# A change to a kernel

A Trainium2 kernel in raw Bass. Each change is traced through the code before it is run; then its result is given, and at the end why.

## The inputs

From the reference program:

~~~python
D_MODEL = 1024
BATCH = 1
SEQ = 512
DEPTH = 2
DEC_BATCH = 8
DEC_SEQ = 8
PAST_LEN = 256
PAGE_SIZE = 128
EPS = 1e-6
DN_HEADS = 4
DN_HEAD_DIM = 128
DN_WIDTH = DN_HEADS * DN_HEAD_DIM
CONV_WIDTH = 4
DN_CHUNK = 64
SWA_GROUPS = ((128, 1), (512, 4), (2048, 16))
N_SWA_GROUPS = len(SWA_GROUPS)
SWA_HEADS = 4
SWA_HEAD_DIM = 64
SWA_WIDTH = N_SWA_GROUPS * SWA_HEADS * SWA_HEAD_DIM
SWA_OUT = SWA_HEADS * SWA_HEAD_DIM
SWA_BLOCK = 128
ROPE_THETA = 10000.0
POOL_WINDOWS = (2, 4, 8, 16)
N_POOL_GROUPS = len(POOL_WINDOWS)
POOL_GROUP = 384
POOL_WIDTH = N_POOL_GROUPS * POOL_GROUP
POOL_BUF = max(POOL_WINDOWS) - 1
N_BRANCH = 3
IN_SIZES = (3 * DN_WIDTH, DN_WIDTH, DN_HEADS, DN_HEADS, 3 * SWA_WIDTH, POOL_WIDTH, N_BRANCH * D_MODEL)
IN_COLS = sum(IN_SIZES)
PEER_KEYS = 128
PEER_EXPERTS = PEER_KEYS * PEER_KEYS
PEER_HEADS = 8
PEER_TOPK = 16
PEER_DKEY = 256
PEER_BLOCK = 128
kernel_name = "hybrid_deltanet_dilated_pool_peer_step"
~~~

The reference program's inputs, by name, type and shape:

~~~text
x_prompt: float32 [1, 512, 1024]
x_sample: float32 [8, 8, 1024]
state_delta: float32 [2, 8, 4, 128, 128]
state_conv: float32 [2, 8, 3, 1536]
cache_win0: float32 [2, 8, 128, 2, 4, 64]
cache_win1: float32 [2, 8, 256, 2, 4, 64]
cache_win2: float32 [2, 8, 256, 2, 4, 64]
state_pool: float32 [2, 8, 15, 1536]
norm_mix: float32 [2, 1024]
w_in: float32 [2, 1024, 8968]
conv_w: float32 [2, 4, 1536]
a_log: float32 [2, 4]
dt_bias: float32 [2, 4]
dn_norm: float32 [2, 128]
w_pool: float32 [2, 4, 384, 384]
pool_scale: float32 [2, 1536]
w_branch: float32 [2, 2304, 1024]
w_out: float32 [2, 1024, 1024]
norm_ffn: float32 [2, 1024]
peer_query: float32 [2, 1024, 2048]
peer_subkeys: float32 [2, 2, 128, 128]
peer_up: float32 [2, 16384, 1024]
peer_down: float32 [2, 16384, 1024]
norm_final: float32 [1024]
~~~

## The kernel

This version passes the check below. Parts that the changes do not touch are left out, as marked.

~~~python
import itertools
import math
import numpy as np
from contextlib import ExitStack
import concourse.bass as bass
from concourse import mybir
F32 = mybir.dt.float32
U32 = mybir.dt.uint32
ALU = mybir.AluOpType
ACT = mybir.ActivationFunctionType
AX = mybir.AxisListType
D = 1024
DEPTH = 2
SEQ, NB, NT = 512, 8, 8
# ... lines 15 to 20 left out
SLOTS, SD = 4, 64
# ... lines 22 to 30 left out
KEYS, PH, TOPK = 128, 8, 16
EXPERTS = KEYS * KEYS
NQ = PH * 2
P = 128
TILES = 5
KT = D // P
NS = NB * NT
TOK = SEQ + NS
# ... lines 39 to 45 left out
def cols(n):
    return slice(n * P, n * P + ROWS[n])
# ... lines 48 to 103 left out
        self.loaded = make("loaded")
# ... lines 105 to 115 left out
        self.pe_c = make("pe_c")
        self.pe_d = make("pe_d")
        self.pe_e = make("pe_e")
        self.act_a = make("act_a")
        self.act_b = make("act_b")
        self.act_c = make("act_c")
        self.act_d = make("act_d")
        self.act_e = make("act_e")
# ... lines 124 to 135 left out
        self.normed = make("normed")
        self.turned = make("turned")
# ... lines 138 to 155 left out
        self.out_sum = experts("out_sum")
        self.x_added = experts("x_added")
        self.hT_a = experts("hT_a")
        self.hT_b = experts("hT_b")
        self.scored0 = experts("scored0")
# ... lines 161 to 179 left out
        self.pool_stored = keep("pool_stored")
# ... lines 181 to 190 left out
AT_MIX, AT_LATE, AT_WORK = 0, 8192, 16384
# ... lines 192 to 217 left out
def ident(g, rows=P):
    return table(g, "ident", rows)[:, 0:rows]
# ... lines 220 to 224 left out
    g.turn = 1 - g.turn
    g.s = g.sets[g.turn]
def clear_other_set(pool, g):
    for first, last in g.runs[1 - g.turn]:
        pool.sem_clear(range(first, last + 1))
def clear_single(pool, runs):
    for first, last in runs:
# ... lines 232 to 303 left out
        last = nc.tensor.matmul(part_b(g, u), weights(k), rhs(k)[:, HALF:TOK], start=k == 0, stop=k == nk - 1)
# ... lines 305 to 313 left out
def load_slabs(sp, g, ring, sources, ahead=0):
# ... lines 315 to 331 left out
def delta_stage(nc, g, t, o, l, slab):
# ... lines 333 to 338 left out
    ring = inner("ring", [P, 2, 4096])
# ... lines 340 to 506 left out
def delta_chunks(nc, g, t, o, l, zT, cc, vecs, ab, heads, gb, sb, slab):
# ... lines 508 to 513 left out
    qT = lambda n, h: cc[:, h, cols(n)]
# ... lines 515 to 530 left out
    turn = lambda unit: units.index(unit) % 2 if units.index(unit) >= wide else 0
# ... lines 532 to 540 left out
    with nc.Block() as block:
        @block.tensor
        def _(pe):
# ... lines 544 to 607 left out
            for k, step in enumerate(steps):
# ... lines 609 to 612 left out
                if k == TILES + 1:
                    pe.wait_ge(s.banks_read, TILES)
                    pe.wait_ge(s.act_c, TILES)
# ... lines 616 to 624 left out
        def _(act):
# ... lines 626 to 631 left out
            for u in range(BY_DVE, 2 * TILES):
                act.wait_ge(s.pe_e, u + 1)
                nc.scalar.copy(rows_from(u), g.ps[0:ROWS[u // 2], u % 2, :]).then_inc(s.act_e, 1)
            for k, step in enumerate(steps):
                if k < TILES:
# ... lines 637 to 642 left out
                    nc.scalar.activation(egr[:, (n % 2) * 512:(n % 2) * 512 + H * r].rearrange("p (h c) -> p h c", h=H),
                                         bank(2, P, r), ACT.Exp).then_inc(s.act_c, 1)
                for n, j in step:
                    if j:
# ... lines 647 to 649 left out
                        nc.scalar.copy(heads_of(mid, n), bank(mid_bank((n, j)), ROWS[n], ROWS[n])).then_inc(s.act_a, 1)
        @block.vector
        def _(dve):
# ... lines 653 to 659 left out
            for u in range(BY_DVE):
                dve.wait_ge(s.pe_e, u + 1)
# ... lines 662 to 677 left out
            def products(n):
                r = ROWS[n]
                dve.wait_ge(s.act_d, 2 * n + 2)
                dve.wait_ge(s.pe_d, n + 1)
# ... lines 682 to 685 left out
                dve.wait_ge(s.act_c, n + 1)
# ... lines 687 to 693 left out
                nc.vector.tensor_tensor(cc[:, 0:H, cols(n)], cc[:, 0:H, cols(n)], e, ALU.mult).then_inc(s.dve_c, 1)
# ... lines 695 to 763 left out
    with nc.Block() as block:
        @block.sync
        def _(sp):
            for h in range(H):
                sp.dma_start(st[:, h], layer(t["state_delta"], l)[:, h].rearrange("b d e -> d b e")).then_inc(s.loaded, 16)
# ... lines 769 to 775 left out
        def _(pe):
            def carried(n):
                pe.wait_ge(s.dve_b, n)
                pe.wait_ge(s.act_a, n + 1)
# ... lines 780 to 787 left out
            def states(n):
# ... lines 789 to 794 left out
                last.then_inc(s.pe_c, 1)
            def outputs(n):
                if n == 1:
                    pe.wait_ge(s.act_a, 4)
                if n >= 2:
                    pe.wait_ge(s.normed, n - 1)
# ... lines 801 to 805 left out
                last.then_inc(s.pe_d, 1)
            def turns(n):
                pe.wait_ge(s.normed, n + 1)
                if n:
                    pe.wait_ge(s.out_done, n)
                else:
                    pe.wait_ge(s.act_a, 5)
                for h in range(H):
                    last = nc.tensor.transpose(g.ps[:, 0, h * P:(h + 1) * P], rows_out[:, n % 2, h * HD:(h + 1) * HD], ident(g))
                last.then_inc(s.turned, 1)
# ... lines 816 to 822 left out
            def sample_carried():
                pe.wait_ge(s.loaded, 64)
                pe.wait_ge(s.act_a, 5)
# ... lines 826 to 846 left out
            def sample_squares():
                pe.wait_ge(s.act_c, 1)
                pe.wait_ge(s.dve_d, 3)
                nc.tensor.matmul(g.ps[:, 2, 0:H * NS], g.ones[:], sq, start=True, stop=True).then_inc(s.pe_e, 1)
# ... lines 851 to 858 left out
            for n in range(TILES):
# ... lines 860 to 867 left out
                if n >= 2:
                    pe.wait_ge(s.act_a, n - 1)
# ... lines 870 to 921 left out
        def _(act):
            link = Link(act, s.link_act)
            def turned_w(n):
                act.wait_ge(s.summed, n + 1)
                r = ROWS[n]
                nc.scalar.mul(wT[:, n * 512:n * 512 + H * r], g.ps[:, n % 2, 0:H * r], -1.0).then_inc(s.act_a, 1)
            def squares(n):
                act.wait_ge(s.pe_d, n + 1)
# ... lines 930 to 942 left out
            for half in range(2):
                nc.scalar.copy(carried_rows[:, half], g.ps[:, sample_bank[half], :]).then_inc(s.act_b, 1)
# ... lines 945 to 947 left out
            for half in range(2):
                nc.scalar.copy(query_rows[:, half], g.ps[:, sample_bank[half], :]).then_inc(s.act_b, 1)
            act.wait_ge(s.pe_b, 3)
            nc.scalar.copy(sample_new, bank(6, NS, HD)).then_inc(s.act_b, 1)
# ... lines 952 to 954 left out
            nc.scalar.activation(sq, g.ps[:, 7, 0:H * NS], ACT.Square).then_inc(s.act_c, 1)
# ... lines 956 to 960 left out
        def _(dve):
            link = Link(dve, s.link_dve)
            def new_values(n):
                dve.wait_ge(s.x_sum, n)
                dve.wait_ge(s.u_copied, n + 1)
                if n >= 3:
                    dve.wait_ge(s.pe_d, n - 1)
                nc.vector.tensor_tensor(vnew[:, n % 2], u_rows[:, n], bank(2, P, HD), ALU.add).then_inc(s.dve_d, 1)
            def next_state(n):
                dve.wait_ge(s.pe_c, n + 1)
                if n:
                    dve.wait_ge(s.pe_d, n)
# ... lines 973 to 987 left out
            def scaled(n):
                dve.wait_ge(s.rooted, n + 1)
                if n >= 2:
                    dve.wait_ge(s.turned, n - 1)
                nc.vector.tensor_tensor(rows_out[:, n % 2].rearrange("p (h e) -> p h e", h=H), bank(out_bank(n), P, HD),
                                        bc(mean[:, n], 2, HD), ALU.mult).then_inc(s.normed, 1)
            def gated(n):
                dve.wait_ge(s.turned, n + 1)
# ... lines 996 to 1021 left out
            dve.wait_ge(s.act_c, 1)
            nc.vector.tensor_tensor(g.oa[:, :, cols(4)], bank(7, P, NS), z_of(4), ALU.mult).then_inc(s.link_dve, 1)
# ... lines 1024 to 1029 left out
            dve.wait_ge(s.pe_e, 1)
# ... lines 1031 to 1045 left out
class Gates:
# ... lines 1047 to 1050 left out
        self.ring, self.out = sb("gate_ring", [P, GATE_RING, KT, P]), sb("gate_out", [P, GATE_OUT, TOK])
    def load(self, eng, i):
        j, b = divmod(i, 3)
        c = C_G + b * D + j * P
        eng.dma_start(self.ring[:, i % GATE_RING], self.w[:, :, c:c + P]).then_inc(self.g.s.gate_weights[i % GATE_RING], 16)
# ... lines 1056 to 1071 left out
    def copy(self, act, v, bank=7):
        g, s = self.g, self.g.s
        i, at = v // 2, v % 2 * HALF
        if v % 2 == 0 and (self.l or i >= GATE_OUT):
            act.wait_ge(s.gate_stored[i % GATE_OUT], 16 * (self.l * (GATE_UNITS // GATE_OUT) + i // GATE_OUT))
        act.wait_ge(s.gate_sum, self.l * 2 * GATE_UNITS + v + 1)
        self.nc.scalar.copy(self.out[:, i % GATE_OUT, at:at + HALF], g.ps[:, bank, 0:HALF]).then_inc(s.gate_copied, 1)
# ... lines 1079 to 1083 left out
def window_stage(nc, g, t, o, l, slots, slab):
    late, sb = g.space(AT_LATE), g.space(AT_WORK)
# ... lines 1086 to 1088 left out
    turned = sb.above()
# ... lines 1090 to 1099 left out
WB = 384
# ... lines 1101 to 1113 left out
def window_in(nc, g, t, o, l, slab, vals, vals_s, qkT, qkT_s, gates, sb):
    s = g.s
    ring = (slab, sb("ring", [P, KT, WB]))
# ... lines 1117 to 1122 left out
    turned = lambda n: qkT[:, :, cols(n)] if n < 4 else qkT_s
    with nc.Block() as block:
        @block.sync
        def _(sp):
            for i in range(1, 6):
                if i >= 2:
                    sp.wait_ge(s.slab_free, i - 1)
                sp.dma_start(ring[i % 2][:], window_slab(t, l, i)).then_inc((s.slab0, s.slab1)[i % 2], 16)
# ... lines 1131 to 1148 left out
        def _(pe):
            for i in range(6):
# ... lines 1151 to 1155 left out
                for n in range(TILES):
# ... lines 1157 to 1168 left out
                    if i == 5:
                        pe.wait_ge(s.dve_a, 2 * n + 2)
                        for j in range(3):
                            v = 3 * n + j
                            if v >= 4:
                                pe.wait_ge(s.act_c, v - 3)
# ... lines 1175 to 1183 left out
        def _(act):
            for i in range(6):
                for n in range(TILES):
# ... lines 1187 to 1189 left out
                    if n < 4:
                        nc.scalar.copy(dst, g.ps[0:r, u % 4, 0:WB]).then_inc(s.act_b, 1)
                    else:
                        nc.scalar.copy(dst[:, 0:WB // 2], g.ps[0:NS, u % 4, 0:WB // 2]).then_inc(s.link_act, 1)
                        nc.scalar.copy(dst[:, WB // 2:WB], g.ps[NS:P, u % 4, 0:WB // 2]).then_inc(s.act_b, 1)
                    if i == 5 and n == 0:
                        act.wait_ge(s.delta_stored, DELTA_STORES * (l + 1))
                    for j in range(3 if i == 5 else 0):
                        v = 3 * n + j
                        act.wait_ge(s.pe_b, v + 1)
                        nc.scalar.copy(turned(n)[:, 4 * j:4 * j + 4, :],
                                       g.ps[:, 4 + v % 4, :].rearrange("p (k c) -> p k c", k=4)[:, :, 0:ROWS[n]]).then_inc(s.act_c, 1)
# ... lines 1202 to 1214 left out
def window_prompt(nc, g, o, l, vals, vals_s, qkT, gates, caches, sb):
# ... lines 1216 to 1219 left out
    qT = lambda n, i, h: qkT[(h % 2) * SD:(h % 2 + 1) * SD, 2 * i + h // 2, cols(n)]
# ... lines 1221 to 1231 left out
    place = lambda a, i: (4, a * 256) if i == 0 else (2 * a + i - 1, 0)
# ... lines 1233 to 1244 left out
    with nc.Block() as block:
# ... lines 1246 to 1258 left out
        def _(pe):
            def scores(v):
# ... lines 1261 to 1264 left out
                for a, k in ((0, 0), (1, 1), (0, 1), (1, 2), (0, 2), (1, 0)):
                    i, m0, m = seg[k][0:3]
                    bank, at = place(a, i)
                    if (a, k) == (1, 0):
                        pe.wait_ge(s.pe_d, v + 1)
                    last = nc.tensor.matmul(g.ps[:, bank, at:at + m * P], qT(n, i, h0 + a), kTt(m0, m0 + m, i, h0 + a), start=True, stop=True)
                    if (a, k) == (0, 0):
                        last.then_inc(s.pe_d, 1)
                last.then_inc(s.pe_a, 1)
            def turn(u, q):
                m = min(4, len(tiles_of(units[u][0])) - 4 * q)
                if m <= 0:
                    return
                bank_free(pe, "quad", u, q)
                for j in range(4 * q, 4 * q + m):
                    last = nc.tensor.transpose(g.ps[:, shared_bank("quad", u, q), (j - 4 * q) * P:(j - 4 * q + 1) * P], sc[:, u % 2, j * P:(j + 1) * P], ident(g))
                last.then_inc(s.pe_b, 1)
# ... lines 1282 to 1295 left out
            def values(v):
# ... lines 1297 to 1305 left out
                last.then_inc(s.pe_c, 1)
# ... lines 1307 to 1310 left out
        def _(act):
            quad = 0
            def exps(u):
# ... lines 1314 to 1316 left out
                nc.scalar.activation(sc[:, u % 2, 0:w], sc[:, u % 2, 0:w], ACT.Exp, bias=stat[:, u % 2, 1:2], scale=SD ** -0.5,
                                     accum_out=stat[:, u % 2, 2:3]).then_inc(s.act_a, 1)
            exps(0)
            for u in range(len(units)):
# ... lines 1321 to 1324 left out
                if u >= 2:
                    act.wait_ge(s.pe_c, u // 2)
# ... lines 1327 to 1341 left out
        def _(dve):
# ... lines 1343 to 1358 left out
            def last(v):
                n, h0 = units[2 * v]
                dve.wait_ge(s.pe_c, v + 1)
                nc.vector.tensor_copy(g.ob[:, h0 // 2, cols(n)], g.ps[:, shared_bank("values", v, 0), 0:P]).then_inc(s.dve_c, 1)
            first(0)
            for u in range(len(units)):
                w = segments(units[u][0])[1]
                dve.wait_ge(s.act_a, u + 1)
# ... lines 1367 to 1384 left out
        self.keys = sb("kc", [P, KEY_RING, 5, 256])
# ... lines 1386 to 1399 left out
def window_samples(nc, g, t, l, vals_s, qkT_s, gates, caches, turned, low, high, slots):
# ... lines 1401 to 1411 left out
    with nc.Block() as block:
# ... lines 1413 to 1426 left out
        def _(pe):
            def keys(q):
                if q >= 2:
                    pe.wait_ge((s.act_a, s.dve_a)[q % 2], (q - 2) // 2 + 1)
                for e in range(4 * q, 4 * q + 4):
                    b, (j, pair) = e // 10, divmod(e % 10, 2)
                    if b >= KEY_RING and (e % 10 == 0 or e == 4 * q):
                        pe.wait_ge(key_rows[b % KEY_RING], 48 * (b // KEY_RING))
                    last = nc.tensor.transpose(g.ps[:, q % 2, (e % 4) * P:(e % 4 + 1) * P],
                                               caches.keys[:, b % KEY_RING, j, pair * P:(pair + 1) * P], ident(g))
                last.then_inc(s.pe_a, 1)
            def gate(i):
                gates.project(pe, first_gate + i, gate_bank(i), 1 if gate_bank(i - 1) != gate_bank(i) and i > 9 else 0)
            def scores(u):
                half, pair = S_UNITS[u]
                bank = score_bank(u)
                if pair == 0:
                    pe.wait_ge(s.act_a, 5 * (half + 1))
# ... lines 1445 to 1447 left out
                if u >= 2:
                    pe.wait_ge(s.act_c, u - 1)
# ... lines 1450 to 1461 left out
            def turn(u):
                half = S_UNITS[u][0]
                bank, own = score_bank(u), slice(half * S_OWN, (half + 1) * S_OWN)
                pe.wait_ge(s.dve_d, u + 1)
                for j in range(5):
                    nc.tensor.transpose(g.ps[:, bank + j // 4, (j % 4) * P:(j % 4 + 1) * P], sc[u % 2][:, j * P:(j + 1) * P], ident(g))
                for i in range(3):
                    last = nc.tensor.matmul(g.ps[own, bank + 1, (1 + i) * P:(2 + i) * P],
                                            sc[u % 2][:, S_CACHED + i * S_OWN:S_CACHED + (i + 1) * S_OWN], ident(g), start=True, stop=True)
                last.then_inc(s.pe_d, 1)
            def values(u):
                half, pair = S_UNITS[u]
                own = slice(half * S_OWN, (half + 1) * S_OWN)
                pe.wait_ge(s.act_c, u + 1)
# ... lines 1476 to 1487 left out
                last.then_inc(s.pe_e, 1)
# ... lines 1489 to 1526 left out
        def _(act):
            def keys(q):
                act.wait_ge(s.pe_a, q + 1)
                if q == 10:
                    act.wait_ge(s.pe_b, 2)
                nc.scalar.copy(key_group(q), g.ps[:, 0, :].rearrange("p (k c) -> p k c", k=4)).then_inc(s.act_a, 1)
# ... lines 1533 to 1538 left out
            def turned(u):
                act.wait_ge(s.pe_d, u + 1)
                if u >= 2:
                    act.wait_ge(s.pe_e, u - 1)
                nc.scalar.copy(pT[:, u % 2, 0:4], g.ps[:, score_bank(u), :].rearrange("p (k c) -> p k c", k=4)).then_inc(s.act_c, 1)
# ... lines 1544 to 1572 left out
        def _(dve):
            link = Link(dve, s.link_dve)
            def keys(q):
                dve.wait_ge(s.pe_a, q + 1)
                if q == 11:
                    dve.wait_ge(s.pe_b, 2)
                nc.vector.tensor_copy(key_group(q), g.ps[:, 1, :].rearrange("p (k c) -> p k c", k=4)).then_inc(s.dve_a, 1)
            def first(u):
                bank = score_bank(u)
                dve.wait_ge(s.pe_b, u + 1)
                if u >= 2:
                    dve.wait_ge(s.pe_d, u - 1)
# ... lines 1585 to 1594 left out
            def turned(u):
                half, bank = S_UNITS[u][0], score_bank(u) + 1
                own = slice(half * S_OWN, (half + 1) * S_OWN)
                dve.wait_ge(s.pe_d, u + 1)
                if u >= 2:
                    dve.wait_ge(s.pe_e, u - 1)
                nc.vector.tensor_copy(pT[:, u % 2, 4], g.ps[:, bank, 0:P]).then_inc(s.link_dve, 1)
                link.n += 1
                nc.vector.tensor_copy(pT[own, u % 2, 5:8], g.ps[own, bank, P:4 * P].rearrange("p (k c) -> p k c", k=3)).then_inc(s.dve_c, 1)
                dve.wait_ge(s.link_dve, link.n)
            def out(u):
                half, pair = S_UNITS[u]
                at = SEQ + half * S_OWN
                dve.wait_ge(s.pe_e, u + 1)
# ... lines 1609 to 1657 left out
def pool_stage(nc, g, t, o, l, oc, slots, merge, gates):
# ... lines 1659 to 1674 left out
    with nc.Block() as block:
        @block.sync
        def _(sp):
            sp.dma_start(old[:], layer(t["state_pool"], l).rearrange("b j c -> (b j) c")).then_inc(s.loaded, 16)
# ... lines 1679 to 1681 left out
            sp.dma_start(pool_s[:, 0:PBUF - NT], layer(t["state_pool"], l)[:, NT:PBUF]).then_inc(s.pool_stored, 16)
            sp.wait_ge(s.slab_free, 1)
            sp.dma_start(pool_slab(slots, 2), pool_weights(t, l, 2)).then_inc(s.slab1, 16)
            sp.wait_ge(s.pe_d, 6)
# ... lines 1686 to 1690 left out
            sp.wait_ge(s.pe_d, 12)
# ... lines 1692 to 1696 left out
        def _(pool):
# ... lines 1698 to 1704 left out
            for k in range(G):
                i = k % 2
                pool.wait_ge(s.dve_a, 6 * k + 6)
                if k >= 2:
                    pool.wait_ge(s.pe_c, k - 1)
# ... lines 1710 to 1713 left out
        def _(pe):
            def old_rows(k):
                gi = group(k)
                if k == 0:
                    pe.wait_ge(s.loaded, 16)
                elif k == 1:
                    pe.wait_ge(s.dve_b, 1)
                else:
                    pe.wait_ge(s.act_c, k - 1)
                for c in range(3):
                    last = nc.tensor.transpose(g.ps[:, 7, c * 120:(c + 1) * 120], old[:, (3 * gi + c) * P:(3 * gi + c + 1) * P],
                                               ident(g, 120))
                last.then_inc(s.pe_b, 1)
            def tails(k):
                pe.wait_ge(s.pool_a, 2 * k + 2)
                pe.wait_ge(s.dve_b, min(k + 2, G))
                for c in range(3):
                    last = nc.tensor.transpose(g.ps[0:PBUF + NS, 7, c * P:(c + 1) * P], tail[:, k % 2, c, :], ident(g))
                last.then_inc(s.pe_c, 1)
            def maps(k):
                pe.wait_ge(maps_in[k % 2], 16 * (k // 2 + 1))
                pe.wait_ge(s.dve_c, 3 * k + 3)
                for c in range(3):
                    for a in range(2):
# ... lines 1738 to 1743 left out
                        last.then_inc(s.pe_d, 1)
            def raw(p):
# ... lines 1746 to 1751 left out
                if p >= 2:
                    pe.wait_ge(s.act_a, p - 1)
                    pe.wait_ge(s.dve_a, 2 * (p - 1))
                for k in range(KT):
                    weights = w[:, k, (u % 4) * P:(u % 4 + 1) * P]
                    nc.tensor.matmul(bank_a(p), weights, g.hT[:, k, 0:HALF], start=k == 0, stop=k == KT - 1)
                    last = nc.tensor.matmul(bank_b(p), weights, g.hT[:, k, HALF:TOK], start=k == 0, stop=k == KT - 1)
# ... lines 1759 to 1777 left out
        def _(act):
            def raw(p):
# ... lines 1780 to 1784 left out
                nc.scalar.copy(ext[:, k % 2, c, PBUF:PBUF + HALF], bank_a(p)).then_inc(s.act_a, 1)
            def rows(k):
                gi = group(k)
                act.wait_ge(s.pe_c, k + 1)
                nc.scalar.copy(new[:, gi * PG:(gi + 1) * PG], g.ps[0:PBUF + NS, 7, 0:PG]).then_inc(s.act_c, 1)
            def scale(k):
                for c in range(3):
                    u = 3 * group(k) + c
                    for a in range(2):
                        m = 6 * k + 2 * c + a
                        act.wait_ge(s.pe_d, m + 1)
# ... lines 1796 to 1808 left out
        def _(dve):
# ... lines 1810 to 1823 left out
            def means(p):
                k, (gi, c) = p // 3, unit(p)
                w, e, d = POOLS[gi], ext[:, k % 2, c], diff[:, k % 2, c]
                dve.wait_ge(s.act_a, p + 1)
# ... lines 1828 to 1834 left out
                if k >= 2:
                    dve.wait_ge(s.pe_d, 6 * (k - 1))
# ... lines 1837 to 1855 left out
POOL_STORES = 16 * (2 + NB)
def store_pool(sp, g, o, l, new):
    sp.dma_start(layer(o["pool_p"], l)[0], new[0:PBUF]).then_inc(g.s.pool_stored, 16)
    for b in range(NB):
        sp.dma_start(layer(o["pool_s"], l)[b, PBUF - NT:], new[PBUF + b * NT:PBUF + (b + 1) * NT]).then_inc(g.s.pool_stored, 16)
BRANCHES = ((4, 0), (2, 4), (12, 6))
MERGE_RING = 3
class Merge:
# ... lines 1864 to 1876 left out
    def loaded(self, eng, j):
        uses = len(range(j % MERGE_RING, KT, MERGE_RING))
        eng.wait_ge(self.g.s.merge_in[j % MERGE_RING], 32 * (self.l * uses + j // MERGE_RING + 1))
class Output:
    ORDER = (4, 0, 1, 2, 3)
    def __init__(self, nc, g, t, l, oc, merge, rows, late):
        self.nc, self.g, self.l, self.merge, self.rows, self.late = nc, g, l, merge, rows, late
# ... lines 1884 to 1886 left out
        self.merged, self.w_out, self.term = sb("merged", [P, KT, TOK]), sb("w_out", [P, KT, D]), sb("term", [P, TOK])
        self.gam, self.junk, self.ss = sb("gam", [P, D]), sb("junk", [P, D]), sb("ss", [P, 8])
        self.columns = [(j, b) for j in range(KT) for b in range(3)]
        self.units = len(self.columns)
    def place(self, n):
        return self.ORDER.index(n)
    def added(self, n):
        return 2 * (self.place(n) + 1)
    def bank(self, n, i):
        return 7 if n == 4 else 4 + 2 * (n % 2) + i
    def sync(self, sp, store_state):
# ... lines 1898 to 1900 left out
        for j in range(MERGE_RING, KT):
# ... lines 1902 to 1904 left out
        sp.dma_start(self.gam[:], self.gamma.broadcast_to([P, D])).then_inc(s.loaded2, 16)
    def turn(self, pe, n):
        nc, g, s, v, r = self.nc, self.g, self.g.s, self.place(n), ROWS[n]
        pe.wait_ge(s.normed, v + 1)
# ... lines 1909 to 1918 stand in the diff
                merge.loaded(pe, j)
            if u >= 2:
                pe.wait_ge(s.branch_read, u - 1)
            nk, k0 = BRANCHES[b]
            for k in range(nk):
                w = merge.weights(j)[:, k0 + k, :]
                nc.tensor.matmul(g.ps[:, u % 2, 0:HALF], w, self.src[b][:, k, 0:HALF], start=k == 0, stop=k == nk - 1)
                last = nc.tensor.matmul(g.ps[:, 2 + u % 2, 0:HALF], w, self.src[b][:, k, HALF:TOK], start=k == 0, stop=k == nk - 1)
            last.then_inc(s.branch_sum, 1)
        pe.wait_ge(s.w_out_in, 16)
        pe.wait_ge(s.merged_done, KT)
        for v, n in enumerate(self.ORDER):
            if v >= 2:
                pe.wait_ge(s.x_added, 2 * (v - 1))
            if n == 4:
                for k in range(KT):
                    for i in range(2):
                        last = nc.tensor.matmul(g.ps[i * NS:(i + 1) * NS, self.bank(n, i), :], merged[:, k, cols(n)],
                                                w_out[:, k, i * 512:(i + 1) * 512], start=k == 0, stop=k == KT - 1)
                last.then_inc(s.out_sum, 2)
            else:
                for i in range(2):
                    for k in range(KT):
# ... lines 1942 to 1974 stand in the diff
            dve.wait_ge(s.branch_sum, u + 1)
            to, gt = (self.merged[:, j, :] if b == 0 else self.term[:]), self.merge.gate(j)[:, b]
            nc.vector.tensor_tensor(to[:, 0:HALF], gt[:, 0:HALF], g.ps[:, u % 2, 0:HALF], ALU.mult).then_inc(s.link_dve, 1)
            link.n += 1
            nc.vector.tensor_tensor(to[:, HALF:TOK], gt[:, HALF:TOK], g.ps[:, 2 + u % 2, 0:HALF], ALU.mult).then_inc(s.branch_read, 1)
            dve.wait_ge(s.branch_read, u + 1)
            if b:
                link(nc.vector.tensor_tensor(self.merged[:, j, :], self.merged[:, j, :], self.term[:], ALU.add))
            if b == 2:
# ... lines 1984 to 1989 stand in the diff
                at = i * NS if n == 4 else 0
                nc.vector.tensor_tensor(part, part, g.ps[at:at + r, self.bank(n, i), :], ALU.add).then_inc(s.x_added, 1)
# ... lines 1992 to 1999 stand in the diff
            nc.vector.scalar_tensor_tensor(out=self.rows[0:r, n, :], in0=g.x[0:r, n, :], scalar=root, in1=self.gam[0:r, :],
                                           op0=ALU.mult, op1=ALU.mult).then_inc(s.normed, 1)
        self.turned(dve, nc.vector.tensor_copy, self.ORDER[-1], 1)
class Late:
    def __init__(self, room):
        self.places = room[:].rearrange("p (i d) -> p i d", i=LATE)
        parts, at = [], 0
        for shape in ((KT, TOK), (3, KT, P), (2, P), (2, P)):
# ... lines 2008 to 2012 left out
        self.hT, self.ring, self.keys, self.keysT = parts
class Router:
    def __init__(self, nc, g, sb, sc, sc0, ids, gates):
        self.nc, self.g, self.sc, self.sc0, self.ids, self.gates = nc, g, sc, sc0, ids, gates
# ... lines 2017 to 2030 left out
    def part(self, dve, link, n, h, k):
        r, v, g = ROWS[n], self.nc.vector, self.g
        if k < 2:
            if n == 0:
                dve.wait_ge(g.s.scored0, 2 * h + k + 1)
            else:
                dve.wait_ge(g.s.scored, 2 * (2 * h + k + 1))
            data = self.sc0[0:r, h % 2, k] if n == 0 else self.sc[0:r, n - 1, 2 * h + k]
# ... lines 2039 to 2077 left out
HEADS = [(n, h) for h in range(PH) for n in range(TOGETHER)] + [(n, h) for n in range(TOGETHER, TILES) for h in range(PH)]
BY_GROUP = [(n, h * TOPK + c) for n, h in HEADS[:(TILES - 1) * PH] for c in range(0, TOPK, GROUP)]
BY_GROUP += [(TILES - 1, c) for c in range(0, COUNT[TILES - 1], GROUP)]
TILE_END = [max(i for i, (m, c) in enumerate(BY_GROUP) if m == n) for n in range(TILES)]
EARLY, LATE = 8, 4
PLACES = EARLY + LATE
EXTENDED = 25 * EARLY
Q_RING = 3
def place_of(q):
    if q < EXTENDED:
        return q % EARLY
    return (EARLY + (q - EXTENDED)) % PLACES
PLACE = [place_of(q) for q in range(PAIRS)]
USES = [PLACE.count(i) for i in range(PLACES)]
LAST = [max([k for k in range(q) if PLACE[k] == PLACE[q]], default=-1) for q in range(PAIRS)]
TURN = [PLACE[:q].count(PLACE[q]) for q in range(PAIRS)]
def score_expert_stage(nc, g, t, l, rows, sc, sc0, ids, gates, router, late, w_q, out, sb, store_state):
# ... lines 2095 to 2097 left out
    early, qT = g.space(AT_WORK)("early", [P, EARLY, 2 * D]), sb("qT", [P, 2, TOK])
    dot, gel, weight = (sb(name, [P, 2, GROUP]) for name in ("dot", "gel", "weight"))
    diag = sb("diag", [P, DIAGS, P])
    place = lambda q: early[:, PLACE[q]] if PLACE[q] < EARLY else late.places[:, PLACE[q] - EARLY]
    unit_ring = (s.slab0, s.slab1, s.map0)
# ... lines 2103 to 2116 left out
    with nc.Block() as block:
        @block.sync
        def _(sp):
# ... lines 2120 to 2122 left out
            sp.dma_start(late.keys[:], layer(t["peer_subkeys"], l).rearrange("s k d -> k s d")).then_inc(s.loaded, 16)
            for u in range(NQ):
                if u >= Q_RING:
                    sp.wait_ge(s.pe_a, asked(u - Q_RING))
                sp.dma_start(late.ring[:, u % Q_RING], w_q(u)).then_inc(unit_ring[u % Q_RING], 16)
            sp.wait_ge(s.normed, 1)
# ... lines 2129 to 2134 left out
        def _(pool):
            clear_other_set(pool, g)
            for i, (n, c0) in enumerate(BY_GROUP):
                if n == TILES - 1 and c0 == 0:
                    pool.wait_ge(s.doubled, 48)
                elif n < TILES - 1 and c0 % TOPK == 0:
                    pool.wait_ge(s.routed, HEADS.index((n, c0 // TOPK)) + 1)
                for k in range(GROUP):
                    q, c = i * GROUP + k, c0 + k
                    if q == EXTENDED:
                        pool.wait_ge(s.pe_b, NQ)
                    if LAST[q] >= 0:
                        pool.wait_ge(s.downs_done, LAST[q] + 1)
                    pool.indirect_dma_start(place(q), None, table_rows,
                                            bass.IndirectOffsetOnAxis(ap=ids[:, n, c:c + 1], axis=0)).then_inc(s.pair[PLACE[q]], 16)
# ... lines 2150 to 2156 stand in the diff
                    router.normalise(dve, link, *opened[-1])
# ... lines 2158 to 2166 stand in the diff
                for k in range(GROUP):
                    q = i * GROUP + k
                    up = place(q)[:, 0:D]
                    dve.wait_ge(s.pair[PLACE[q]], landed(q))
                    nc.vector.scalar_tensor_tensor(out=up, in0=up, scalar=1.0, in1=rows[:, n, :], op0=ALU.mult,
                                                   op1=ALU.mult, accum_out=dot[:, i % 2, k:k + 1]).then_inc(s.dots_done, 1)
                if i in slots:
                    route(*slots[i])
# ... lines 2175 to 2182 left out
        @block.scalar
        def _(act):
            def query(i):
                u, a = halves[i]
                act.wait_ge(s.pe_a, i + 1)
# ... lines 2188 to 2196 stand in the diff
                    if u >= 4:
                        act.wait_ge(s.routed, TOGETHER * (u // 2 - 2) + 1)
                    nc.scalar.copy(sc0[:, u // 2 % 2, u % 2, :], g.ps[:, 6, 0:P]).then_inc(s.scored0, 1)
                nc.scalar.copy(sc[:, 0:3, u, :], g.ps[:, 6, P:].rearrange("p (n k) -> p n k", n=3)).then_inc(s.scored, 1)
                nc.scalar.copy(sc[0:NS, 3, u, :], g.ps[0:NS, 7, 0:P]).then_inc(s.scored, 1)
            def copy_x(n):
# ... lines 2203 to 2217 stand in the diff
            scores(0)
            scores(1)
            for u in (2, 3):
                query(2 * u)
# ... lines 2222 to 2225 left out
            for i, (n, c0) in enumerate(BY_GROUP):
# ... lines 2227 to 2233 left out
                for k in range(GROUP):
# ... lines 2235 to 2237 left out
                    nc.scalar.activation(diag[:, q % DIAGS, 0:ROWS[n]], table(g, "ident" if ROWS[n] == P else "ident2"), ACT.Copy,
# ... lines 2239 to 2250 left out
        def _(pe):
            def query(i):
                u, a = halves[i]
                if a == 0:
                    pe.wait_ge(unit_ring[u % Q_RING], 16 * (u // Q_RING + 1))
                if i >= 2:
                    pe.wait_ge(s.act_a, i - 1)
                for k in range(KT):
# ... lines 2259 to 2267 stand in the diff
                    pe.wait_ge(s.scored, 2 * u)
                pe.wait_ge(s.scored0, max(u, 2))
                for n in range(1 if u < 2 else 0, TILES):
# ... lines 2271 to 2292 stand in the diff
            query(3)
            scores(0)
            scores(1)
            for u in (2, 3):
# ... lines 2297 to 2300 left out
            for i, (n, c0) in enumerate(BY_GROUP):
                r = ROWS[n]
                if c0 == 0:
                    if n >= 2:
                        pe.wait_ge(s.x_copied, n - 1)
                    for m in range(2):
                        nc.tensor.matmul(g.ps[0:r, 2 * (n % 2) + m, :], ident(g, r), g.x[0:r, n, m * 512:(m + 1) * 512],
# ... lines 2308 to 2314 left out
                for k in range(GROUP):
                    q = i * GROUP + k
                    pe.wait_ge(s.diagonal, q + 1)
                    for m in range(2):
                        ins = nc.tensor.matmul(g.ps[0:r, 2 * (n % 2) + m, :], diag[:, q % DIAGS, 0:r],
                                               place(q)[:, D + m * 512:D + (m + 1) * 512], start=False, stop=c0 + k == COUNT[n] - 1)
# ... lines 2321 to 2325 left out
def build(nc, t, o):
    with ExitStack() as ctx:
        g = State()
        sb = lambda name, shape, dt=F32: ctx.enter_context(nc.sbuf_tensor(fresh(name), shape, dt))
# ... lines 2330 to 2355 left out
        g.sets, g.runs, g.turn = [made for made, _ in pairs], [runs for _, runs in pairs], 0
# ... lines 2357 to 2361 left out
        g.before = sb("before", [P, 1])
# ... lines 2363 to 2365 left out
        g.ps = ctx.enter_context(nc.psum_tensor("ps", [P, 8, 512], F32))
        with nc.Block() as block:
            @block.sync
            def _(sp):
                sp.dma_start(g.consts[:], t["consts"]).then_inc(s.loaded, 16)
                sp.dma_start(g.x[:, 0:4, :], t["x_prompt"][0].rearrange("(n p) d -> p n d", p=P)).then_inc(s.loaded, 16)
                sp.dma_start(g.x[0:NS, 4, :], t["x_sample"].rearrange("b t d -> (b t) d")).then_inc(s.loaded, 16)
                sp.wait_ge(s.loaded, 48)
# ... lines 2374 to 2379 left out
        for l in range(DEPTH):
            mix = g.space(AT_MIX)
            g.hT = mix("hT", [P, KT, TOK])
            g.oa, g.ob = mix("oa", [P, H, TOK]), mix("ob", [P, 2, TOK])
            slab = g.space(AT_SLAB)("slab", [P, KT, WB])
# ... lines 2385 to 2392 left out
            sc, sc0 = g.space(AT_MIX)("sc", [P, TILES - 1, NQ, KEYS]), ffn("sc", [P, 2, 2, KEYS])
            router = Router(nc, g, ffn, sc, sc0, ids, gates)
            late = Late(g.space(AT_LATE)("late", [P, LATE * 2 * D]))
            w_q = lambda u: rows_of(layer(t["peer_query"], l))[:, :, u * P:(u + 1) * P]
            out = Output(nc, g, t, l, oc, merge, rows, late)
            score_expert_stage(nc, g, t, l, rows, sc, sc0, ids, gates, router, late, w_q, out, ffn, lambda sp: store_pool(sp, g, o, l, new))
# ... lines 2399 to 2433 left out
~~~

## The check

Each version is built for the chip and then run in the instruction-level simulator with its race detector on. The run must end, and the outputs must be finite and agree with the reference within bounds. A version can fail by a data race, a semaphore race, a deadlock, NaN or inf, wrong values, a read of memory that it has not written, or a refusal by the build. The simulator fills memory that was never written with NaN and refuses most reads of bytes that still belong to an earlier tile.

## Change 1, to the kernel above

~~~diff
--- before.py
+++ after.py
@@ -1909,10 +1909,14 @@
         if v >= 2:
             pe.wait_ge(s.hT_a, v - 1)
             pe.wait_ge(s.hT_b, v - 1)
+        if n == 1:
+            pe.wait_ge(s.act_c, 1)
+        if n == 2:
+            pe.wait_ge(s.scored0, 2)
         for k in range(KT):
             last = nc.tensor.transpose(g.ps[:, 2 * (v % 2) + k // 4, (k % 4) * P:(k % 4) * P + r], self.rows[0:r, n, k * P:(k + 1) * P], ident(g, r))
         last.then_inc(s.turned, 1)
-    def tensor(self, pe, keys):
+    def tensor(self, pe, first_queries, first_scores):
         nc, g, s, merge, merged, w_out = self.nc, self.g, self.g.s, self.merge, self.merged, self.w_out
         for u, (j, b) in enumerate(self.columns):
             if b == 0:
@@ -1942,33 +1946,37 @@
                         last = nc.tensor.matmul(g.ps[:, self.bank(n, i), :], merged[:, k, cols(n)], w_out[:, k, i * 512:(i + 1) * 512],
                                                 start=k == 0, stop=k == KT - 1)
                     last.then_inc(s.out_sum, 1)
-            if n == 3:
-                keys()
-            if v:
-                self.turn(pe, self.ORDER[v - 1])
+                    if i == 0:
+                        self.turn(pe, self.ORDER[v - 1])
+                        if n == 2:
+                            first_scores()
+            if n == 1:
+                first_queries()
     def turned(self, eng, copy, n, half):
         g, s, v = self.g, self.g.s, self.place(n)
         eng.wait_ge(s.turned, v + 1)
         copy(self.late.hT[:, 4 * half:4 * half + 4, cols(n)],
              g.ps[:, 2 * (v % 2) + half, :].rearrange("p (k c) -> p k c", k=4)[:, :, 0:ROWS[n]]).then_inc((s.hT_a, s.hT_b)[half], 1)
-    def scalar(self, act, keys):
+    def scalar(self, act, first_queries, first_scores):
         nc, g, s = self.nc, self.g, self.g.s
         for j in range(KT):
             self.merge.loaded(act, j)
             nc.scalar.activation(self.merge.gate(j), self.merge.gate(j), ACT.Sigmoid).then_inc(s.gate_open, 1)
         for v, n in enumerate(self.ORDER):
             r = ROWS[n]
+            if v:
+                self.turned(act, nc.scalar.copy, self.ORDER[v - 1], 0)
+            if n == 2:
+                first_scores()
             act.wait_ge(s.x_added, 2 * v + 2)
             if v:
                 act.wait_ge(s.squared, v)
             nc.scalar.activation(self.junk[0:r], g.x[0:r, n, :], ACT.Square, accum_out=self.ss[0:r, n:n + 1]).then_inc(s.squared, 1)
-            if n == 3:
-                keys()
-            if v:
-                self.turned(act, nc.scalar.copy, self.ORDER[v - 1], 0)
             act.wait_ge(s.mean_in, v + 1)
             nc.scalar.activation(self.ss[0:r, n:n + 1], self.ss[0:r, n:n + 1], ACT.Sqrt).then_inc(s.rooted, 1)
-    def vector(self, dve, link):
+            if n == 1:
+                first_queries()
+    def vector(self, dve, link, first_route):
         nc, g, s = self.nc, self.g, self.g.s
         for u, (j, b) in enumerate(self.columns):
             dve.wait_ge(s.gate_open, j + 1)
@@ -1984,6 +1992,10 @@
                 dve.sem_inc(s.merged_done, 1)
         for v, n in enumerate(self.ORDER):
             r, root = ROWS[n], self.ss[0:ROWS[n], n:n + 1]
+            if v:
+                self.turned(dve, nc.vector.tensor_copy, self.ORDER[v - 1], 1)
+            if n == 2:
+                first_route()
             for i in range(2):
                 part = g.x[0:r, n, i * 512:(i + 1) * 512]
                 dve.wait_ge(s.out_sum, 2 * v + (2 if n == 4 else i + 1))
@@ -1992,8 +2004,6 @@
             dve.wait_ge(s.squared, v + 1)
             link(nc.vector.tensor_scalar(root, root, 1.0 / D, EPS, ALU.mult, ALU.add))
             nc.vector.reciprocal(root, root).then_inc(s.mean_in, 1)
-            if v:
-                self.turned(dve, nc.vector.tensor_copy, self.ORDER[v - 1], 1)
             dve.wait_ge(s.rooted, v + 1)
             if v == 0:
                 dve.wait_ge(s.loaded2, 16)
@@ -2150,7 +2160,6 @@
         @block.vector
         def _(dve):
             link = Link(dve, s.link_dve)
-            out.vector(dve, link)
             opened = []
             def route(n, h, k):
                 if k == 0 and (n, h) != (0, 0):
@@ -2158,9 +2167,11 @@
                 router.part(dve, link, n, h, k)
                 if k == 3:
                     opened.append((n, h))
-            dve.wait_ge(s.pool_stored, (l + 1) * POOL_STORES)
-            for k in range(4):
-                route(0, 0, k)
+            def first_route():
+                dve.wait_ge(s.pool_stored, (l + 1) * POOL_STORES)
+                for k in range(4):
+                    route(0, 0, k)
+            out.vector(dve, link, first_route)
             for i, (n, c0) in enumerate(BY_GROUP):
                 if (n, c0) == (TILES - 1, 0):
                     dve.wait_ge(s.doubled, 48)
@@ -2188,9 +2199,17 @@
                 if u >= 2:
                     act.wait_ge(s.pe_b, u - 1)
                 nc.scalar.copy(qT[:, u % 2, a * HALF:(a + 1) * HALF], g.ps[:, 4 + i % 2, 0:HALF]).then_inc(s.act_a, 1)
-            def first_scores(u):
-                act.wait_ge(s.pe_d, u + 1)
-                nc.scalar.copy(sc0[:, 0, u, :], g.ps[:, 6 + u, 0:P]).then_inc(s.scored0, 1)
+            def first_queries():
+                act.wait_ge(s.pool_stored, (l + 1) * POOL_STORES)
+                act.wait_ge(s.pe_c, 1)
+                nc.scalar.copy(late.keysT[:], g.ps[:, 0, 0:2 * P].rearrange("p (i k) -> p i k", i=2)).then_inc(s.act_c, 1)
+                for u in range(2):
+                    act.wait_ge(s.pe_e, u + 1)
+                    nc.scalar.copy(qT[:, u, cols(0)], g.ps[:, 2 + u, 0:P]).then_inc(s.act_e, 1)
+            def first_scores():
+                for u in range(2):
+                    act.wait_ge(s.pe_d, u + 1)
+                    nc.scalar.copy(sc0[:, 0, u, :], g.ps[:, 2 + u, 0:P]).then_inc(s.scored0, 1)
             def scores(u):
                 act.wait_ge(s.pe_b, u + 1)
                 if u >= 2:
@@ -2203,15 +2222,9 @@
                 act.wait_ge(s.summed, n + 1)
                 r = ROWS[n]
                 nc.scalar.copy(g.x[0:r, n, :].rearrange("p (a c) -> p a c", a=2), g.ps[0:r, 2 * (n % 2):2 * (n % 2) + 2, :]).then_inc(s.x_copied, 1)
-            def keys():
-                act.wait_ge(s.pe_c, 1)
-                nc.scalar.copy(late.keysT[:], g.ps[:, 5, 0:2 * P].rearrange("p (i k) -> p i k", i=2)).then_inc(s.act_c, 1)
-            out.scalar(act, keys)
-            act.wait_ge(s.pool_stored, (l + 1) * POOL_STORES)
+            out.scalar(act, first_queries, first_scores)
             query(0)
             query(1)
-            first_scores(0)
-            first_scores(1)
             out.turned(act, nc.scalar.copy, 3, 0)
             query(2)
             query(3)
@@ -2259,9 +2272,23 @@
                     last = nc.tensor.matmul(g.ps[:, 4 + i % 2, 0:HALF], late.ring[:, u % Q_RING, k, :],
                                             late.hT[:, k, a * HALF:(a + 1) * HALF], start=k == 0, stop=k == KT - 1)
                 last.then_inc(s.pe_a, 1)
-            def first_scores(u):
-                pe.wait_ge(s.act_a, u + 1)
-                nc.tensor.matmul(g.ps[:, 6 + u, 0:P], qT[:, u, cols(0)], late.keysT[:, u, :], start=True, stop=True).then_inc(s.pe_d, 1)
+            def first_queries():
+                pe.wait_ge(s.loaded, 16)
+                for i in range(2):
+                    last = nc.tensor.transpose(g.ps[:, 0, i * P:(i + 1) * P], late.keys[:, i, :], ident(g))
+                last.then_inc(s.pe_c, 1)
+                pe.wait_ge(s.hT_a, out.place(0) + 1)
+                pe.wait_ge(s.hT_b, out.place(0) + 1)
+                for u in range(2):
+                    pe.wait_ge(unit_ring[u], 16)
+                    for k in range(KT):
+                        last = nc.tensor.matmul(g.ps[:, 2 + u, 0:P], late.ring[:, u, k, :], late.hT[:, k, cols(0)], start=k == 0, stop=k == KT - 1)
+                    last.then_inc(s.pe_e, 1)
+            def first_scores():
+                pe.wait_ge(s.act_c, 1)
+                for u in range(2):
+                    pe.wait_ge(s.act_e, u + 1)
+                    nc.tensor.matmul(g.ps[:, 2 + u, 0:P], qT[:, u, cols(0)], late.keysT[:, u, :], start=True, stop=True).then_inc(s.pe_d, 1)
             def scores(u):
                 pe.wait_ge(s.act_a, asked(u))
                 if u:
@@ -2271,22 +2298,14 @@
                     last = nc.tensor.matmul(g.ps[0:ROWS[n], 6 + n // 4, (n % 4) * P:(n % 4 + 1) * P], qT[:, u % 2, cols(n)],
                                             late.keysT[:, u % 2, :], start=True, stop=True)
                 last.then_inc(s.pe_b, 1)
-            def keys():
-                pe.wait_ge(s.loaded, 16)
-                pe.wait_ge(s.x_added, out.added(2))
-                for i in range(2):
-                    last = nc.tensor.transpose(g.ps[:, 5, i * P:(i + 1) * P], late.keys[:, i, :], ident(g))
-                last.then_inc(s.pe_c, 1)
-            out.tensor(pe, keys)
+            out.tensor(pe, first_queries, first_scores)
+            pe.wait_ge(s.x_added, out.added(2))
             pe.wait_ge(s.hT_a, out.place(2) + 1)
             pe.wait_ge(s.hT_b, out.place(2) + 1)
             query(0)
-            pe.wait_ge(s.act_c, 1)
             query(1)
+            out.turn(pe, 3)
             pe.wait_ge(s.x_added, out.added(3))
-            first_scores(0)
-            first_scores(1)
-            out.turn(pe, 3)
             pe.wait_ge(s.hT_a, TILES)
             pe.wait_ge(s.hT_b, TILES)
             query(2)
~~~

### Trace

1. Hunks in order.
 - `Output.turn`: waits `act_c>=1` for n==1 and `scored0>=2` for n==2.
 - `Output.tensor`: `turn` moves between the two halves of a tile. `first_scores` runs inside tile 2, `first_queries` after tile 1.
 - `Output.scalar`: `turned` moves to the top of a tile, with `first_scores` at n==2 and `first_queries` at n==1.
 - `Output.vector`: `turned` moves to the top, and a new `first_route` runs at n==2.
 - Vector block: `route(0, 0, k)` moves from after `out.vector` into it.
 - Scalar and tensor closures: key transposes go to bank 0; tile 0 queries and scores go to banks 2 and 3; new uses of `pe_e` and `act_e`; writes to `qT`, `keysT`, `sc0`.
 - Tensor tail: `added(2)` wait, `query(0)`, `query(1)`, `turn(3)`, `added(3)` wait.

2. PE order with ORDER = (4,0,1,2,3). v=0: tile 4, bank 7. v=1: tile 0 in bank 4, `turn(4)` in banks 0,1, then bank 5. v=2: tile 1 in bank 6, `turn(0)` in banks 2,3, bank 7, then `first_queries`. v=3: tile 2 in bank 4, `turn(1)` in banks 0,1, `first_scores` in banks 2,3, then bank 5. v=4: tile 3 in bank 6, `turn(2)` in banks 2,3, then bank 7.

3. Does the key transpose into bank 0 overtake ACT's read of tile 4 there? `turn(0)` waited for `normed>=2`. DVE gives that after `rooted>=2`, which ACT gives after its copy from bank 0 at the top of v=1. The Trainium skill (PSUM page) states that ScalarE's queue is strict FIFO. The chain orders the read first.

4. Banks 2 and 3. `first_queries` waits for `hT_a>=2` and `hT_b>=2`, so the tile 0 copies have left both banks and `hT[:, :, cols(0)]` is written. `first_scores` overwrites bank 2+u only after `act_e>=u+1`, the copy that read it. `turn(2)` waits for `scored0>=2`, the copies that read the scores. `turn(1)` waits for `act_c>=1` before reusing bank 0, and `hT_b>=1` frees bank 1. These close.

5. Is there a cycle?
 - v=1: DVE waits `turned>=1`. PE gives it after `normed>=1` from v=0, then PE issues half 1, giving `out_sum` 4.
 - v=2: DVE and ACT wait `turned>=2`, which comes after `normed>=2`. `out_sum` reaches 6, and `x_added` 6 lets ACT square. ACT then enters `first_queries`, whose `pe_c` and `pe_e` need `hT>=2`, given at the top of v=2.
 - v=3: PE waits `normed>=3`, `act_c>=1`, `act_e` 1 and 2. ACT copies the scores before `x_added>=8`. DVE's `first_route` needs `scored0` 1 and 2, then does its adds.
 - v=4: `turn(2)` waits `normed>=4`, after those adds.
 No cycle in the printed lines. The lines inside `Output.sync` that issue the pool store are left out.

6. Tail. `query(0)` and `query(1)` use banks 4,5 after `x_added>=8`, and hT for tiles 0 to 2 after `hT>=4`. `turn(3)` uses banks 0,1 after `hT>=3`. `scores` uses banks 6,7 after `x_added>=10`. The ACT `query(0)` copy rewrites `qT` cols(0) only after `pe_a>=1`, and PE's matmuls complete in program order behind `first_scores`. The ring units are refilled only after `pe_a` counts. These close.

7. What else does the moved route release? The Pool body is printed whole: for i=0, (n,c0)=(0,0), its only gate is `pool.wait_ge(s.routed, HEADS.index((n, c0 // TOPK)) + 1)`, that is `routed>=1`. For q=0 to 7, `LAST[q]` is -1, so there is no `downs_done` wait. Each gather writes `early[:, PLACE[q]]`, with PLACE 0 to 7.

8. Which instruction raises `routed` to 1? The body of `Router.part` is left out. The old DVE stream still fixes it: after `route(0, 0, k)` for k=0..3 comes the loop, and at i=0 it waits `dve.wait_ge(s.pair[PLACE[q]], landed(q))`. That needs gather 0, which needs `routed>=1`. Nothing stands between, and `normalise` for (0,0) runs only at a later route. So, as the old version passes, the four parts release `routed` themselves. In the new version they run at v=3, at `if n == 2: first_route()`.

9. Does `early` share bytes with live Output tiles? Their placement line is left out, so sizes decide. `early` is 8·2048·4 = 65536 B from AT_WORK=16384 words, so it ends at word 32768 = 131072 B. Late's four parts are 4608+3072+256+256 = 8192 words, filling AT_LATE to AT_WORK. `x` and `rows` add 20480 B each: 172032 B. The Trainium skill's SBUF page gives about 208 KiB usable, 212992 B, leaving 40960 B. The mix area below AT_LATE has 32768 B, of which `oa` and `ob`, still sources of the branches, take 13824 B: 18944 B free. Together 59904 B, before `qT` (4608 B), `sc0` (2048 B), constants, ids, gates and diag.
 Output needs merged 18432, w_out 32768, term 2304, gam 4096, junk 4096, ss 32 = 61728 B; without the dead `term`, 59424 B. After `qT` and `sc0` only 53248 B remain. They cannot all avoid `early`, so live Output tiles lie under it.

10. Are those tiles live when the gathers start? The eight gathers together cover all of `early`. On DVE, `first_route` precedes the adds of tile 2 and thus `normed` 4. PE's `turn(2)` waits for `normed>=4`, so the bank 7 matmuls of tile 3, reading `merged[:, k, cols(3)]` and `w_out[:, k, 512:1024]`, always come later than the route. ACT's squares into `junk` and DVE's multiplies by `gam` for tiles 2 and 3 also remain. No wait in the Pool loop names `out_sum`, `normed` or `x_added`.

11. What ordered this before? `route(0, 0, ...)` followed `out.vector`, whose last line `self.turned(..., self.ORDER[-1], 1)` waits `turned>=5`. PE gave that after every `w_out` matmul, and `normed` 5 came after the last use of `gam` and `junk`. The move drops that chain. `pool_stored`, which is kept, covers only the `new` rows.

12. Weighing. The PSUM banks, new semaphores and wait graph close. The gathers into `early` are unordered with reads of `w_out`, `merged` or `gam` and with squares into `junk` on every schedule. Wrong values would follow from the same overlap, but the race detector should meet the unordered pair first. The forecast is a data race in SBUF between the Pool gathers and Output's remaining accesses.

Verdict before the run: it fails with a data race (chance of passing: 6 in 100).

### Result

The version failed with a data race.

~~~text
RaceCondition: Single-core race (core 0)
WRITE(early_1_6110) without proper synchronization with prior op READ(merged_1_6104) which is PE instruction #3027, but this WRITE is only synchronized with PE instructions through #3026. The current op is SDMA packets on SWDGE queue 0 (qPoolDynamic) engines 0,1,2,3,4,5,6,7,8,9,10,11,12,13,14,15 (#51 on engine 0).
Prior Instruction I-16375 :  PE Matmult out=[dt.float32@ps_set+2560:[[4096, 128], [1, 512]]] in=[dt.float32@w_out_1_6105_set+512:[[8192, 128], [1, 512]], dt.float32@merged_1_6104_set+256:[[4608, 128], [1, 128]]] start_tensor_calc=True stop_tensor_calc=False tile_size=(128, 128) tile_position=(0, 0) 
Current Instruction I-6194 :  PL DMACopy out=[dt.float32@early_1_6110_set:[[16384, 128], [1, 2048]]] in=[dt.float32@in_peer_set:[[2048, 32768], [1, 2048]], dt.uint32@ids_1_6088_set:[[640, 128], [1, 1]], R[Pool_last_index_6192]] queue=qPoolDynamic mode=Copy oob_is_err=True cce_op=AluOpType.bypass single_packet=False ant_dge_precooked=False  update:S[pair0]+=16
~~~

## Trying a fix

Step 10 found it: the gather into `early_1_6110` overtakes reads of `merged_1_6104`. PE #3027 writes bank 5, tile 2's second half, just after `first_scores`. Besides `routed`, Pool must await Output's last use; `normed` at `TILES` gives that without moving the route back.

~~~diff
--- before.py
+++ after.py
@@ -2145,4 +2145,5 @@
         def _(pool):
             clear_other_set(pool, g)
+            pool.wait_ge(s.normed, TILES)
             for i, (n, c0) in enumerate(BY_GROUP):
                 if n == TILES - 1 and c0 == 0:
~~~

DVE raises `normed` to 5 after its last multiply by `gam`; the waits on `out_sum`, `squared` and `rooted` put the last reads of `merged` and `w_out` and the use of `junk` before it. Nothing leading there needs a gather, so no cycle forms, and `normed` gets no later increment. The remaining risk is an overlap between the route's left-out scratch or `qT` and Output tiles; the run already passed the route once, so passing is likely. Chance of passing: 84 in 100.

The patched version passed the check.

The run confirms that holding the gathers until `normed` 5 removes the race; the patched version was not run on a chip. It cures the fault and keeps the early route, but the gathers no longer run beside Output's remaining matmuls and norm work on tiles 2 and 3. "Output's last use" is too wide: `out.turn(pe, 3)` reads `rows` after that count. Waits per place inside the gather loop could hold less; which bytes need less rests on the left-out layout.

## Why change 1 failed

Inside one block, a write into shared bytes by another engine or DMA queue must be ordered after their earlier reads, by a wait or a chain of waits. The moved route raises `routed`, the only gate of the first gathers, without waiting for the matmuls of tile 2's second half and of tile 3. Before the change, the route followed `out.vector`, whose last `turned` waits for `turned` 5, behind every output matmul. A chip can go wrong too: the Trainium skill's overview calls unsynced access to the same memory a real hazard, and the gathers can replace operands still to be read.

The trace in hindsight. The forecast of the change was right. Steps 7 to 11 decided it. Step 10 chose tile 3's bank 7 matmuls as its example; the checker met an earlier read of the same kind, which step 2 had placed after `first_scores`. One detail of step 5 is false: `pe_c` does not need `hT>=2`, because PE issues the key transposes in `first_queries` before its `hT_a` and `hT_b` waits; only `pe_e` needs them. The finding of no cycle is unaffected. Step 11 is loose on one point: `pool_stored` also counts the copy into `pool_s` in `pool_stage`, besides the stores of `new`; neither orders the gathers behind Output's reads. The sums recount: 59904 - 4608 - 2048 = 53248 B against 59424 B needed. Step 8 inferred the `routed` increment because `Router.part` is left out, and step 9 inferred the overlap because placement is left out; the message confirms the overlap with `merged` and the early release. Overlap with `gam` or `junk` is not named by the message; the `normed` wait of the patched version covers both in any case.

To carry over. When a step that releases another engine or DMA queue is moved earlier, list everything that the released work reads or writes, and check that waits, direct or through a chain, still order it after the conflicting accesses which the old position covered implicitly.
